# A change to a kernel

A Trainium2 kernel in Tile. Each change is traced through the code before it is run; then its result is given, and at the end why.

## The inputs

From the reference program:

~~~python
D_MODEL = 1024
BATCH = 1
SEQ = 256
DEPTH = 1
MEM_LEN = 256
SSM_WIDTH = 512
SSM_GROUP = 16
SSM_GROUPS = SSM_WIDTH // SSM_GROUP
SSM_STATE = 64
DSA_HEADS = 8
DSA_HEAD_DIM = 64
IDX_HEADS = 4
IDX_DIM = 64
IDX_TOPK_MAX = 256
Q_BLOCK = 128
MEM_HEADS = 4
MEM_HEAD_DIM = 128
N_BRANCHES = 3
ROPE_THETA = 10000.0
N_GROUPS = 4
EXPERTS_PER_GROUP = 8
N_EXPERTS = N_GROUPS * EXPERTS_PER_GROUP
TOP_K_EXPERTS = 2
EXPERT_FF = 512
EPS = 1e-6
IN_SPLITS = (SSM_WIDTH, DSA_HEADS * DSA_HEAD_DIM, DSA_HEAD_DIM, DSA_HEAD_DIM, IDX_HEADS * IDX_DIM, IDX_DIM, IDX_HEADS, MEM_HEADS * MEM_HEAD_DIM, N_BRANCHES * D_MODEL)
IN_COLS = sum(IN_SPLITS)
F32 = jnp.float32
DEPTH_2 = 2
SWA_HEADS = 8
SWA_KV_HEADS = 2
SWA_HEAD_DIM = 64
SWA_WINDOW = 128
SWA_BLOCK = 128
GLA_HEADS = 4
GLA_DK = D_MODEL // 2 // GLA_HEADS
GLA_DV = D_MODEL // GLA_HEADS
GLA_GATE_RANK = 16
GLA_TAU = 16.0
GLA_CHUNK = 64
D_FF = 2816
SWA_Q_W = SWA_HEADS * SWA_HEAD_DIM
SWA_KV_W = SWA_KV_HEADS * SWA_HEAD_DIM
def setup_inputs(seed=0):
    out = dict(first_inputs(seed))
    for name, value in second_inputs(seed + 1).items():
        if name != "x":
            out[name + "_2"] = value
    return out
def setup_inputs(seed=0):
    import zlib
    import numpy as np
    out = dict(_drawn_inputs(seed))
    spreads = {}
    factors = {'g_mem': 2.828,
     'lam_re': 8.0,
     'g_q': 3.005,
     'g_k': 4.494,
     'g_qm': 4.674,
     'g_km': 3.171,
     'b_group': 3.103,
     'b_expert': 3.42,
     'ffn1_norm_2': 4.233,
     'mix_norm_2': 3.057,
     'swa_q_norm_2': 8.0,
     'swa_k_norm_2': 8.0,
     'swa_sinks_2': 4.661,
     'gla_gate_bias_2': 2.988,
     'gla_out_norm_2': 6.419,
     'ffn2_norm_2': 5.13}
    for name, (base, spread) in spreads.items():
        noise = np.random.default_rng([zlib.crc32(name.encode()), seed]).standard_normal(out[name].shape)
        drawn = base * np.exp(spread * noise) if base else spread * noise
        out[name] = __import__('jax').numpy.asarray(drawn.astype(out[name].dtype))
    for name, factor in factors.items():
        out[name] = (out[name] * factor).astype(out[name].dtype)
    return out
~~~

## The kernel

This version passes the check below. Parts that the changes do not touch are left out, as marked.

~~~python
import math
from contextlib import ExitStack
import numpy as np
import concourse.bass as bass
import concourse.tile as tile
from concourse import mybir
F32 = mybir.dt.float32
F32R = mybir.dt.float32r
BF = mybir.dt.bfloat16
I32 = mybir.dt.int32
AF = mybir.ActivationFunctionType
OP = mybir.AluOpType
AX = mybir.AxisListType
PS = bass.MemoryType.PSUM
D = 1024
T = 256
KD = D // 128
EPS = 1e-6
NEG = -1e30
# ... lines 20 to 26 left out
def cols(w):
    k, n = w.shape
    return w.reshape(k // 128, 128, n // 128, 128).transpose(1, 2, 0, 3).reshape(128, n // 128 * k)
def rows(w):
    k, n = w.shape
    return w.reshape(k // 128, 128, n).transpose(1, 0, 2).reshape(128, k // 128 * n)
# ... lines 33 to 37 left out
CONSTS = {
    "cbase": [("ident", 128), ("ones32", 32), ("selb", 32), ("pick1", 1), ("pick4", 4), ("pick8", 8), ("mhalf", 32),
              ("halfpi", 1), ("inv", 1), ("rmat", 640)],
    "cmoe": [("desc", 32), ("slots", 32), ("before", 128), ("ones", 128)],
    "cblk2": [("one", 1), ("cos2", 256), ("sin2", 256), ("bandf", 384)],
}
def pack_consts(c):
    return {n: np.concatenate([c[k].reshape(128, -1) for k, _ in v], 1) for n, v in CONSTS.items()}
# ... lines 46 to 58 stand in the diff
        p2 = self.ps[:, T:]
        for t in range(2):
            nc.tensor.matmul(p2[:, t * n:(t + 1) * n], part[:nr, t * 128:(t + 1) * 128], self.pick[:nr, :n],
                             start=t == 0, stop=True, skip_group_check=True)
        ms = pool.tile([128, 2, n], F32, name="rs_ms", tag="rs_ms", bufs=4)
        fl = lambda t: t.rearrange("p a b -> p (a b)")
        if N is None:
            nc.vector.tensor_scalar(fl(ms), p2[:, :2 * n], 1.0 / self.width, EPS, op0=OP.mult, op1=OP.add)
        else:
            nc.vector.scalar_tensor_tensor(ms, p2[:, :2 * n].rearrange("p (a b) -> p a b", a=2), 1.0 / self.width,
                                           N.r2.to_broadcast([128, 2, n]), op0=OP.mult, op1=OP.mult)
            nc.vector.tensor_scalar(fl(ms), fl(ms), EPS, None, op0=OP.add)
        r = out if out is not None else pool.tile([128, 2, n], F32, name="rs_r", tag="rs_r", bufs=4)
        nc.gpsimd.tensor_tensor(r, ms, K.mhalf[:, :2 * n].rearrange("p (a b) -> p a b", a=2), op=OP.pow)
        if N is not None:
            nc.vector.tensor_mul(r, r, N.r.to_broadcast([128, 2, n]))
# ... lines 75 to 77 left out
class Pair:
    def __init__(self, make, name, n, per=4):
        self.per = per
# ... lines 81 to 85 left out
    def chunks(self, i, c, w, s=slice(None)):
        c, k = c // self.per, c % self.per
        return self.t[c][:, k:k + w, i, s]
def half(b, i):
    return b[:, i * T:(i + 1) * T]
def two(b):
    return b.rearrange("p (c t) -> p c t", t=T)
def flat(t):
    return t.rearrange("p c t -> p (c t)")
class Ctx:
    def __init__(self, ctx, nc, tc, d, dbg):
        self.ctx, self.nc, self.tc, self.d, self.dbg_hook = ctx, nc, tc, d, dbg
        self.n = 0
        self.pc = ctx.enter_context(tc.tile_pool(name="consts", bufs=1))
        self.pw = ctx.enter_context(tc.tile_pool(name="wts", bufs=1))
        self.pn = ctx.enter_context(tc.tile_pool(name="norms", bufs=1))
        self.ps = ctx.enter_context(tc.tile_pool(name="psum", bufs=1, space=PS))
        self.unit, self.piece_no, self.more, self.turn, self.loads = None, 0, (None, 0), -1, []
# ... lines 104 to 108 left out
    def bank(self, tag="at"):
        return self.ps.tile([128, 512], F32, name="bk_" + tag, tag=tag, bufs=BANKS[tag])
# ... lines 111 to 132 left out
        self.more, self.turn = (pool, n), -1
    def slot(self, dt):
        return self.pw.tile([128, 2048], dt, name="slot", tag="slot", bufs=N_SLOTS)
# ... lines 136 to 138 left out
    def piece(self):
        nc = self.nc
        u, half = divmod(self.piece_no, 2)
# ... lines 142 to 146 left out
        hi, lo = w[:, :1024], w[:, 1024:]
# ... lines 148 to 158 left out
    def wide(self, bank, w, wsl, h, k, first, last):
        nc = self.nc
        whi, wlo = w
        kw = dict(skip_group_check=True)
        nc.tensor.matmul(bank, whi[:, wsl], h.both(k).rearrange("p a t -> p (a t)"), start=first, stop=False, **kw)
        nc.tensor.matmul(half(bank, 0), wlo[:, wsl], h.part(0, k), start=False, stop=last, **kw)
    def split(self, make, src, name):
        n = src.shape[1]
        P = Pair(make, name, n)
        for c in range(n):
            split_from(self, src[:, c:c + 1], P, c, 1)
        return P
    def chunk_mm(self, outs, h, nk):
        for k in range(nk):
            for out, w, off, first in outs:
# ... lines 174 to 180 stand in the diff
        N = Normed()
        if full:
            N.f = (pool or self.pn).tile([128, KD, T], F32, name="hf", tag=htag, bufs=bufs)
        else:
# ... lines 185 to 191 stand in the diff
                else:
                    hi, lo = N.h.part(0, c), N.h.part(1, c)
# ... lines 194 to 209 stand in the diff
    def over_rows(self, N, bank="ss"):
        nc = self.nc
        pb = self.bank(bank)
        for t in range(2):
            nc.tensor.transpose(pb[:, t * 128:(t + 1) * 128], N.r[:, t].to_broadcast([128, 128]), self.ident)
        N.rb = self.pn.tile([128, T], F32, name="rb", tag="rb", bufs=2)
        nc.vector.tensor_copy(N.rb, pb[:, :T])
    def ffn(self, x, g):
        nc = self.nc
# ... lines 219 to 225 stand in the diff
            hid = {}
            down = {}
            def up(f):
                outs = [(self.bank(tag), self.piece()) for tag in ("dn", "ss")]
                for o in [outs] if f == 0 else [outs[:1], outs[1:]]:
                    for k in range(KD):
                        for bk, w in o:
                            self.wide(bk, w, slice(k * 128, (k + 1) * 128), h, k, k == 0, k == KD - 1)
# ... lines 234 to 236 left out
                hi, lo = hp.part(0, 0), hp.part(1, 0)
                with self.tc.high_priority():
                    for i, (bk, _) in enumerate(outs):
                        nc.scalar.copy(gu[:, i], half(bk, 1))
                        nc.vector.tensor_add(gu[:, i], half(bk, 0), gu[:, i])
# ... lines 242 to 271 left out
def pack1(i):
# ... lines 273 to 283 left out
    kv = i["w_mem_kv"][0]
# ... lines 285 to 295 left out
    one = np.ones((64, 1), np.float32)
# ... lines 297 to 312 left out
        self.K, self.pool, self.shape, self.tag, self.bufs = K, pool, shape, tag, bufs
# ... lines 314 to 317 left out
        self.K.nc.vector.tensor_tensor(out, a, b, op=op)
# ... lines 319 to 328 left out
        self.K.nc.vector.scalar_tensor_tensor(out, a, s, b, op0=op0, op1=op1)
# ... lines 330 to 334 left out
def wrap(S, a):
    hi = 0.0019350051879882812
    lo = 0.0019353071795864769 - hi
# ... lines 338 to 348 left out
def setup1(K, pool):
    nc = K.nc
    V = {}
# ... lines 352 to 354 left out
        V[n] = v[:, o:o + w]
# ... lines 356 to 358 left out
class Ssm:
    def __init__(self, K, pool, V):
        self.K, self.pool, self.V = K, pool, V
# ... lines 362 to 407 left out
        K, pool, nc, turn = self.K, self.pool, self.K.nc, self.turn
# ... lines 409 to 420 left out
        nc.scalar.activation(sn, sn, AF.Sin, scale=-TWO_PI)
        nc.scalar.activation(cs, cs, AF.Sin, scale=-TWO_PI, bias=K.halfpi[:, :1])
        self.cs[c], self.sn[c] = cs, sn
    def chunk(self, u, c, yb):
        K, pool, nc = self.K, self.pool, self.K.nc
        for j in range(4):
# ... lines 427 to 429 left out
            for n in range(2):
                nc.tensor.matmul(bk[:, n * T:(n + 1) * T], self.bl[n][p, c], u[p, c], start=n == 0, stop=True,
                                 skip_group_check=True)
# ... lines 433 to 441 left out
            st = pool.tile([128, 2, T], F32, name="st", tag="s2", bufs=K.n["s2"])
# ... lines 443 to 446 left out
            p2 = pool.tile([128, 2, T], F32, name="p2", tag="s2", bufs=K.n["s2"])
# ... lines 448 to 452 left out
        K, nc = self.K, self.K.nc
# ... lines 454 to 460 left out
def rope1(K, pool, V):
# ... lines 462 to 466 left out
    W = Small(K, pool, [128, T], "a1", K.n["a1"])
    pf = W.t()
    nc.vector.tensor_copy(pf, pi)
    ang = wrap(W, W.ts(pf, V["inv"], OP.mult))
# ... lines 471 to 474 left out
    def parts(src, shape, name):
        out = []
        for n, (op, k) in enumerate(((OP.arith_shift_right, 12), (OP.bitwise_and, 4095))):
            t = pool.tile(shape, I32, name="pint", tag="a1", bufs=K.n["a1"])
            nc.vector.tensor_scalar(t, src, k, None, op0=op)
            f = pool.tile(shape, F32, name=f"{name}{n}")
            nc.vector.tensor_copy(f, t)
# ... lines 482 to 499 stand in the diff
        nc.scalar.activation(P[:, i], P[:, i], AF.Copy, scale=Z[:, i:i + 1])
    for i in range(0, nh, 2):
        bk = K.bank("at")
        for n in range(4):
            nc.tensor.transpose(bk[:, n * 128:(n + 1) * 128], P[:, i + n // 2, (n % 2) * 128:(n % 2 + 1) * 128],
# ... lines 505 to 514 stand in the diff
    with last:
        pl = K.pool(last, "b1u", "right")
        pool = K.pool(early, "b1a")
# ... lines 518 to 524 stand in the diff
        u = pl.tile([128, 4, T], F32, name="u")
# ... lines 526 to 532 stand in the diff
        kk, vw = M["a1"]("kk", shape=(128, 1, T)), M["a1"]("vw", shape=(128, 1, T))
        rs = K.rstd(pool, K.selb, K.pick8, 1, 64)
        project(K, h, 1, gained(K, M, kk, V["gkk"], rs))
        rk = rs.result(N)
        kk = kk[:, 0]
        project(K, h, 1, lambda c, w, ps: nc.scalar.copy(vw, ps))
        vw = vw[:, 0]
        bk = K.bank("at")
        for t in range(2):
            nc.tensor.transpose(bk[:, t * 128:(t + 1) * 128], vw[:, t * 128:(t + 1) * 128], K.ident)
        vt = pool.tile([128, 2, 128], F32, name="vt")
        nc.vector.tensor_mul(vt, half(bk, 0).rearrange("p (a b) -> p a b", a=2), N.r.to_broadcast([128, 2, 128]))
        wi = pool.tile([128, 2, 4], F32, name="wi")
        nc.vector.tensor_scalar(wi, vt[:, :, 64:68], 0.5, None, op0=OP.mult)
        kr = keys(K, M, kk, [rk[:, :, :1], N.r], cos1, sin1)
        r8 = pool.tile([128, 2, 1], F32, name="r8")
        nc.vector.tensor_scalar(r8, N.r, 0.125, None, op0=OP.mult)
        qig, qir = M["a2"]("qig"), M["q2"]("qir")
        project(K, h, 2, lambda c, w, ps: nc.scalar.copy(qig[:, c:c + w], ps))
        rotate(K, M, qir, qig, 2, cos1, sin1)
# ... lines 553 to 564 stand in the diff
            for hd in range(1, 4):
                nc.vector.scalar_tensor_tensor(sc, rel[:, hd % 2, hd // 2], wi[:, t, hd:hd + 1], sc, op0=OP.mult,
                                               op1=OP.add)
            ca = M["a1"]("ca")
            nc.vector.tensor_scalar(ca, posr[0], posc[0][:, t:t + 1], 4096.0, op0=OP.subtract, op1=OP.mult)
            nc.vector.scalar_tensor_tensor(ca, posr[1], posc[1][:, t:t + 1], ca, op0=OP.subtract, op1=OP.add)
            nc.vector.tensor_scalar(ca, ca, 0.0, None, op0=OP.is_le)
            pen = M["a1"]("pen")
            nc.vector.tensor_scalar(pen, ca, -1.0, 1e30, op0=OP.add, op1=OP.mult)
            nc.vector.tensor_mul(sc, sc, ca)
            nc.vector.tensor_add(sc, sc, pen)
            isc.append(sc)
            cas.append(ca)
# ... lines 578 to 582 left out
        for t in range(2):
            nc.vector.scalar_tensor_tensor(cas[t], isc[t], -2e38, cas[t], op0=OP.is_le, op1=OP.mult)
            md = pool.tile([128, T], BF, name=f"madd{t}")
            nc.vector.tensor_scalar(md, cas[t], -1.0, 1e30, op0=OP.add, op1=OP.mult)
            madd.append(md)
        qg, qr = M["b4"]("qg"), M["a4"]("qr")
        rs = K.rstd(pool, K.selb, K.pick8, 8, 64)
# ... lines 590 to 597 stand in the diff
        kmg, vm, qmg = M["m4"]("kmg"), M["m4"]("vm", shape=(128, 2, 512)), M["m4"]("qmg")
        rs = K.rstd(pool, K.ones32, K.pick4, 4, 128)
        project(K, hm, 4, gained(K, M, kmg, V["gkm"], rs))
        rkm = rs.result(Nm)
        for c in range(4):
            if c % 2 == 0:
                bk = K.bank("at")
            for t in range(2):
                nc.tensor.transpose(half(bk, c % 2)[:, t * 128:(t + 1) * 128],
                                    rkm[:, t, c:c + 1].to_broadcast([128, 128]), K.ident)
            if c % 2:
                nc.vector.tensor_mul(kmg[:, c - 1:c + 1], kmg[:, c - 1:c + 1], two(bk))
        g = u
        def state_space(c):
            yb = K.bank("ss")
            if c > 1:
                ssm.tables(c)
            ssm.chunk(u, c, half(yb, 0))
            ssm.gelu(u, c, half(yb, 0), g[:, c])
        state_space(0)
        project_tm(K, Nm, vm)
# ... lines 619 to 621 left out
        rs = K.rstd(pool, K.ones32, K.pick4, 4, 128)
        project(K, h, 4, gained(K, M, qmg, V["gqm"], rs))
        rm = pool.tile([128, 2, 4], F32, name="rm")
        nc.vector.tensor_scalar(rm, rs.result(N), 128 ** -0.5, None, op0=OP.mult)
        pair = lambda n, dt=F32R: L["o8"](n, dt, shape=(128, 4, 2, T))
        odh = Pair(pair, "od", 4)
# ... lines 628 to 646 stand in the diff
        for t in range(2):
            ts = slice(t * 128, (t + 1) * 128)
            ob = K.bank("at")
            banks = []
            for hp in range(2):
                bk = K.bank("at")
                for i in range(2):
# ... lines 654 to 661 stand in the diff
        gh = K.split(pair, g, "gp")
        early.close()
        K.ahead = K.pool(ahead, "ahead")
        gth = [L["g8"]("gth") for _ in range(3)]
        for n in range(3):
            project(K, h, KD, gate(K, N, gth[n]))
        mg = gth[0]
        def glu(c, w, ps):
            nc.scalar.activation(ps, ps, AF.Tanh, scale=0.5)
            nc.vector.tensor_scalar(ps, ps, 0.5, 0.5, op0=OP.mult, op1=OP.add)
            nc.vector.tensor_mul(g[:, c:c + w], ps, g[:, c:c + w])
        project_up(K, gh, 4, glu)
        def merge(m, w, ps):
            t = mg[:, m:m + w]
            nc.vector.scalar_tensor_tensor(t, t, 1.0, ps, op0=OP.add, op1=OP.mult)
# ... lines 677 to 685 left out
        project(K, mgh, KD, residual(K, x), lead=True)
# ... lines 687 to 699 left out
    K.wr = K.pc.tile([128, KD, 36], F32, name="wr")
    nc.gpsimd.dma_start(K.wr, K.d["wr"])
    K.rbias = K.pc.tile([128, 36], F32, name="rbias")
    nc.gpsimd.dma_start(K.rbias, K.d["rb"])
    K.consts("cmoe", K.pc, nc.gpsimd)
def moe(K, x):
    nc, tc = K.nc, K.tc
    with ExitStack() as ctx:
# ... lines 708 to 710 left out
        N = K.norm(x, K.vecs1[:, 16:24], full=True)
# ... lines 712 to 714 left out
        bk = K.bank()
# ... lines 716 to 764 left out
        nc.vector.reduce_sum(gg, ge, axis=AX.X)
# ... lines 766 to 775 left out
        M = tt(oh1, oh2, OP.add, (2, 32))
        bk = K.bank()
        nc.tensor.matmul(bk[:, :32], cc["before"], M[:, 0], start=True, stop=True, skip_group_check=True)
        nc.tensor.matmul(bk[:, 32:64], cc["ones"], M[:, 0], start=False, stop=False, skip_group_check=True)
        nc.tensor.matmul(bk[:, 32:64], cc["before"], M[:, 1], start=False, stop=True, skip_group_check=True)
# ... lines 781 to 783 left out
        for gr in range(8):
# ... lines 785 to 792 left out
            def gather(c):
                bk = K.bank()
                for k in range(2):
                    for t in range(2):
                        f = (2 * c + k) * 128
                        nc.tensor.matmul(bk[:, k * 128:(k + 1) * 128], ht[:, t, f:f + 128],
                                         oh[:, t].rearrange("p a b -> p (a b)"), start=k == 0 and t == 0, stop=t == 1,
                                         skip_group_check=True)
# ... lines 801 to 840 left out
            for n in range(2):
# ... lines 842 to 844 left out
                for k in range(KD):
# ... lines 846 to 848 left out
                    for e in range(4):
                        nc.tensor.matmul(b[32 * e:32 * e + 32], xg[:, k, 32 * e:32 * e + 32],
                                         w[:, 512 * e:512 * e + 512], start=k == 0, stop=k == KD - 1,
                                         skip_group_check=True)
# ... lines 853 to 863 left out
            for c in range(0, KD, 2):
# ... lines 865 to 874 left out
                for m in range(2):
                    nc.tensor.matmul(half(bk, m), y[:, (c + m) * 128:(c + m + 1) * 128], wt, start=m == 0, stop=True,
                                     skip_group_check=True)
                nc.vector.tensor_add(x[:, c:c + 2], x[:, c:c + 2], two(bk))
def overflow(K, pool, x, N, Wov, oi):
# ... lines 880 to 882 left out
    with tc.If(flag > 0):
        if True:
# ... lines 885 to 890 left out
            with tc.For_i(0, 8) as gi:
                for e in range(4):
# ... lines 893 to 895 left out
                    for n in range(2):
                        bks = [K.bank("at"), K.bank("at")]
# ... lines 898 to 914 left out
                    for n in range(2):
                        bks = [K.bank("dn"), K.bank("dn")]
                        for k in range(4):
# ... lines 918 to 923 left out
                            for f in range(4):
                                nc.tensor.matmul(bks[f // 2][:, (f % 2) * T:(f % 2 + 1) * T],
                                                 w[:, f * 128:(f + 1) * 128], hid[:, k], start=k == 0 and f % 2 == 0,
                                                 stop=k == 3, skip_group_check=True)
                        for f in range(2):
                            t = pool.tile([128, 2, T], F32, name="ot", tag="ms", bufs=2)
                            nc.vector.tensor_mul(t, bks[f].rearrange("p (c t) -> p c t", t=T),
# ... lines 931 to 937 stand in the diff
        def f(name, dt=F32, shape=shape):
            return pool.tile(list(shape), dt, name=name, tag=tag, bufs=K.n[tag])
        return f
    sizes = {"1": (128, T), "2": (128, 2, T), "4": (128, 4, T), "8": (128, KD, T)}
    return {t: mk(t, sizes[t[-1]]) for t in tags if t[-1] in sizes}
def project(K, h, n, evac, lead=False):
    for c in range(0, n, 2):
        w = min(2, n - c)
        bk = K.bank("dn")
        outs = [(half(bk, i), K.piece(), 0, i == 0) for i in range(w)]
        for o in [outs] if lead and c == 0 else [[v] for v in outs]:
            K.chunk_mm(o, h, KD)
        evac(c, w, two(bk[:, :w * T]))
def project_up(K, o, n, evac):
    for c in range(0, n, 2):
        bk = K.bank("dn")
# ... lines 954 to 957 left out
def project_tm(K, N, dst):
    nc = K.nc
    h = N.h
    bks = [K.bank("dn"), K.bank("dn")]
# ... lines 962 to 972 left out
def split_from(K, src, P, c, w, s=slice(None)):
    hi, lo = P.chunks(0, c, w, s), P.chunks(1, c, w, s)
    K.nc.scalar.copy(hi, src)
    K.nc.vector.tensor_sub(lo, src, hi.bitcast(F32))
# ... lines 977 to 994 left out
        bk = K.bank("at")
        K.nc.tensor.matmul(bk, K.rmat[:, 0], flat(qg[:, c:c + 2]), start=True, stop=True)
        rope(K, out[:, c:c + 2], M["a2"]("rt"), qg[:, c:c + 2], bk, cos, sin)
def keys(K, M, kg, r, cos, sin):
# ... lines 999 to 1003 left out
    kr = M["k2"]("kr")
# ... lines 1005 to 1012 left out
def gla_scores(K, M, pool, qs, kb, b, between):
# ... lines 1014 to 1020 left out
    for lev in range(9):
# ... lines 1022 to 1035 left out
        ps = K.bank("ss")
# ... lines 1037 to 1057 left out
        else:
            for i in range(8):
                a, h = divmod(i, 4)
                for j in range(4):
                    o = a * 128 + j * 32
                    nc.tensor.matmul(ps[32 * j:32 * j + 32, i * 32:(i + 1) * 32], lhs[:, h, o:o + 32],
                                     rhs[:, h, o:o + 32], start=i == 0, stop=True, skip_group_check=True)
            nc.vector.copy_predicated(sub, K.gmask[:, lev - 3, None, :].to_broadcast([128, 8, 32]),
# ... lines 1066 to 1069 left out
    return AD, AXT
def mix(K, x, l):
    nc, tc = K.nc, K.tc
    V = K.vec2[l]
    with ExitStack() as ctx:
# ... lines 1075 to 1081 stand in the diff
        glr = M["g2"]("glr")
        qs, kb = M["g4"]("qs"), M["g4"]("kb")
        def first(c, w, ps):
            nc.vector.tensor_mul(glr[:, 0], ps[:, 0], N.rb)
            if w > 1:
                nc.vector.scalar_tensor_tensor(qs[:, 0], ps[:, 1], 128 ** -0.5, N.rb, op0=OP.mult, op1=OP.mult)
        project(K, h, 2, first, lead=True)
        b = M["g4"]("gb")
        zm, za = M["g4"]("zm"), M["g4"]("za")
        zb = [K.bank("ss"), K.bank("ss")]
        for c in range(4):
            zc = half(zb[c // 2], c % 2)
            nc.tensor.matmul(zc, K.wgg[:, l, c * 128:(c + 1) * 128], glr[:16, 0], start=c % 2 == 0, stop=True,
                             skip_group_check=True)
            nc.vector.tensor_scalar(zm[:, c], zc, V["gbias"][:, c:c + 1], 0.0, op0=OP.add, op1=OP.min)
            nc.scalar.activation(za[:, c], zc, AF.Abs, bias=V["gbias"][:, c:c + 1])
        nc.scalar.activation(za, za, AF.Exp, scale=-1.0)
        nc.scalar.activation(za, za, AF.Ln, bias=K.one[:, :1])
# ... lines 1100 to 1104 left out
        qg, kg, vf = M["a4"]("qg"), M["a1"]("kg", shape=(128, 1, T)), M["a1"]("vf", shape=(128, 1, T))
        rs = K.rstd(pool, K.selb, K.pick8, 8, 64)
        project(K, h, 4, gained(K, M, qg, V["gq"], rs))
        rq = rs.result(N)
        rs = K.rstd(pool, K.selb, K.pick8, 2, 64)
        project(K, h, 1, gained(K, M, kg, V["gk"], rs))
        rk = rs.result(N)
        kg = kg[:, 0]
        project(K, h, 1, lambda c, w, ps: nc.scalar.copy(vf, ps))
        vf = vf[:, 0]
        def swa_setup():
            bk = K.bank("at")
            for t in range(2):
                nc.tensor.transpose(bk[:, t * 128:(t + 1) * 128], vf[:, t * 128:(t + 1) * 128], K.ident)
            va = pool.tile([128, 2, 128], F32, name="va")
            nc.vector.tensor_mul(va, half(bk, 0).rearrange("p (a b) -> p a b", a=2), N.r.to_broadcast([128, 2, 128]))
# ... lines 1121 to 1184 stand in the diff
                st["s"] = swa_setup()
            elif lev in (4, 6):
                swa((lev - 4) // 2, *st["s"])
        AD, AXT = gla_scores(K, M, pool, qs, kb, b, between)
        vb = pool.tile([128, 2, D], F32, name="vb", tag="b8", bufs=K.n["b8"])
        for hv in range(2):
            project_tm(K, N, vb[:, :, hv * 512:(hv + 1) * 512])
        sr = M["b8"]("sr")
        def silu2(c, w, ps):
            t = sr[:, c:c + w]
            nc.vector.tensor_mul(t, ps, row(N, w))
            th = M["g2"]("rth")[:, :w]
            nc.scalar.activation(th, t, AF.Tanh, scale=0.5)
            nc.vector.scalar_tensor_tensor(t, th, 1.0, t, op0=OP.add, op1=OP.mult)
# ... lines 1199 to 1204 stand in the diff
            o = (c % 2) * T
            vs = slice(c * 128, (c + 1) * 128)
            nc.tensor.matmul(bk[:, o:o + 128], vb[:, 0, vs], AD[:, 0, c // 2], start=c % 2 == 0, stop=True,
                             skip_group_check=True)
            nc.tensor.matmul(bk[:, o + 128:o + 256], vb[:, 0, vs], AXT[:, c // 2], start=False, stop=False,
# ... lines 1210 to 1220 stand in the diff
            for t in range(2):
                nc.tensor.transpose(bk[:, t * 128:(t + 1) * 128], ro[:, t, hd:hd + 1].to_broadcast([128, 128]), K.ident)
            nc.vector.scalar_tensor_tensor(og[:, 2 * hd:2 * hd + 2], og[:, 2 * hd:2 * hd + 2], 0.5,
                                           bk[:, None, :T].to_broadcast([128, 2, T]), op0=OP.mult, op1=OP.mult)
        obh = K.split(lambda n, dt: M["b8"](n, dt, shape=(128, 4, 2, T)), og, "obp")
        gth = [M["gt8"]("gth") for _ in range(2)]
        for n in range(2):
            project(K, h, KD, gate(K, N, gth[n]))
        mg = gth[0]
        def merge_a(m, w, ps):
            nc.vector.scalar_tensor_tensor(mg[:, m:m + w], mg[:, m:m + w], 1.0, ps, op0=OP.add, op1=OP.mult)
        project_up(K, oah, KD, merge_a)
        mgh = Pair(lambda n, dt: M["g4"](n, dt, shape=(128, 2, 2, T)), "mgp", KD, 2)
        project(K, obh, KD, merge_last(K, gth[1], mg, mgh))
        project(K, mgh, KD, residual(K, x), lead=True)
# ... lines 1236 to 1239 left out
        K.nc.vector.scalar_tensor_tensor(tm, tm, 1.0, ps, op0=OP.add, op1=OP.mult)
# ... lines 1241 to 1247 left out
        K.nc.scalar.activation(t, t, AF.Tanh, scale=0.5)
# ... lines 1249 to 1255 left out
def pack2(i):
# ... lines 1257 to 1265 left out
    for l in range(2):
# ... lines 1267 to 1282 left out
        out.append(np.zeros((128, 1024), np.float32))
        ffn(i["ffn2_w_gate_2"][l], i["ffn2_w_up_2"][l], i["ffn2_w_down_2"][l])
    return out
_VN2 = [("ffn1", 8), ("mix", 8), ("gq", 1), ("gk", 1), ("sink", 8), ("gbias", 4), ("gout", 8), ("ffn2", 8)]
def vecs2(i):
# ... lines 1288 to 1294 stand in the diff
    return np.concatenate(out, 1)
def consts():
    c = {}
    c["ident"] = np.eye(128, dtype=np.float32)
    p = np.arange(128)
# ... lines 1300 to 1308 left out
    c["mhalf"] = np.full((128, 32), -0.5, np.float32)
# ... lines 1310 to 1314 left out
    sel = [np.zeros((128, 128), np.float32) for _ in range(2)]
# ... lines 1316 to 1326 left out
    band = np.where((rel >= 0) & (rel < 128), 0, NEG).astype(np.float32)
# ... lines 1328 to 1339 left out
def setup2(K, pool):
    nc = K.nc
    K.consts("cblk2", pool, nc.sync)
    K.wgg = K.const("wgg", pool=pool)
    K.gmask = K.const("gmask", I32, pool=pool)
    K.band = pool.tile([128, 384], BF, name="band")
# ... lines 1346 to 1354 left out
    K.vec2[l] = e
# ... lines 1356 to 1367 left out
def setup_consts(K):
    nc = K.nc
    K.vecs1 = K.pc.tile([128, sum(w for _, w in _VN1)], F32, name="v1")
    nc.scalar.dma_start(K.vecs1, K.d["vecs1"])
    K.consts("cbase", K.pc)
    K.vec2 = {}
    load_vecs2(K, K.pc, 0)
    K.rmat = K.rmat.rearrange("p (n m) -> p n m", n=5)
    K.identb = K.pc.tile([128, 128], BF, name="identb")
# ... lines 1377 to 1379 left out
        K = Ctx(ctx, nc, tc, d, dbg)
# ... lines 1381 to 1420 left out
~~~

## The check

Each version is built for the chip and then run in the instruction-level simulator with its race detector on. The run must end, and the outputs must be finite and agree with the reference within bounds. A version can fail by a data race, a semaphore race, a deadlock, NaN or inf, wrong values, a read of memory that it has not written, or a refusal by the build. The simulator fills memory that was never written with NaN and refuses most reads of bytes that still belong to an earlier tile. Tile gives a tile its slot at its first write; tiles of one tag take their slots in the order in which the code first writes them, while other ready work may be reordered; a deadlock over slots is found when the kernel is built.

## Change 1, to the kernel above

~~~diff
--- before.py
+++ after.py
@@ -46,13 +46,20 @@
 class Rstd:
     def __init__(self, K, pool, sel, pick, npick, width, bank):
         self.K, self.pool, self.sel, self.pick, self.np, self.width = K, pool, sel, pick, npick, width
-        self.ps, self.seen = K.bank(bank), set()
+        self.ps, self.seen, self.todo = K.bank(bank), set(), []
     def add(self, slot, squares):
-        self.K.nc.tensor.matmul(self.ps[32 * slot:32 * slot + 32, :T], self.sel, squares, start=slot not in self.seen,
-                                stop=True, skip_group_check=True)
-        self.seen.add(slot)
+        self.todo.append((slot, squares))
+        if len(self.todo) == 4:
+            self.flush()
+    def flush(self):
+        for slot, squares in self.todo:
+            self.K.nc.tensor.matmul(self.ps[32 * slot:32 * slot + 32, :T], self.sel, squares,
+                                    start=slot not in self.seen, stop=True, skip_group_check=True)
+            self.seen.add(slot)
+        self.todo = []
     def result(self, N=None, out=None):
         K, pool, n, nc = self.K, self.pool, self.np, self.K.nc
+        self.flush()
         nr = 32 * len(self.seen)
         part = K.pn.tile([128, T], F32, name="rs_part", tag="n1", bufs=4)
         nc.scalar.copy(part[:nr], self.ps[:nr, :T])
@@ -174,7 +181,7 @@
                 self.mm3(out, w, slice(off + k * 128, off + (k + 1) * 128), h, k, first and k == 0, k == nk - 1)
     def rstd(self, pool, sel, pick, npick, width, bank="at"):
         return Rstd(self, pool, sel, pick, npick, width, bank)
-    def norm(self, x, g, pool=None, htag="h", full=False, squares="pool", bank="ss"):
+    def norm(self, x, g, pool=None, htag="h", full=False, squares="pool", bank="ss", four=None):
         nc = self.nc
         t1 = lambda n: self.pn.tile([128, T], F32, name=n, tag="n1", bufs=4)
         bufs = self.n[htag] if pool else 2
@@ -185,7 +192,10 @@
             N.h = Pair(lambda n, dt: (pool or self.pn).tile([128, 4, 2, T], dt, name=n, tag=htag, bufs=bufs), "hp", KD)
         rs = self.rstd(self.pn, self.ones32, self.pick1, 1, D, bank)
         for c in range(KD):
-            s = t1("sq")
+            if four is None:
+                s = t1("sq")
+            elif c % 4 == 0:
+                s4 = four("sq")
             with self.tc.high_priority():
                 if full:
                     nc.scalar.activation(N.f[:, c], x[:, c], AF.Copy, scale=g[:, c:c + 1])
@@ -194,16 +204,22 @@
                     nc.scalar.activation(hi, x[:, c], AF.Copy, scale=g[:, c:c + 1])
                     nc.vector.scalar_tensor_tensor(lo, x[:, c], g[:, c:c + 1], hi.bitcast(F32), op0=OP.mult,
                                                    op1=OP.subtract)
-                if full and c >= KD - 2:
+                if four is not None:
+                    if c % 4 == 3:
+                        self.square(squares, s4, x[:, c - 3:c + 1])
+                elif full and c >= KD - 2:
                     nc.vector.tensor_mul(s, x[:, c], x[:, c])
-                elif squares == "pool":
-                    nc.gpsimd.tensor_tensor(s, x[:, c], x[:, c], op=OP.mult)
                 else:
-                    nc.scalar.activation(s, x[:, c], AF.Square)
-            rs.add(c % 4, s)
+                    self.square(squares, s, x[:, c])
+            rs.add(c % 4, s if four is None else s4[:, c % 4])
         N.r = self.pn.tile([128, 2, 1], F32, name="nr", tag="nr", bufs=4)
         rs.result(out=N.r)
         return N
+    def square(self, engine, dst, src):
+        if engine == "pool":
+            self.nc.gpsimd.tensor_tensor(dst, src, src, op=OP.mult)
+        else:
+            self.nc.scalar.activation(dst, src, AF.Square)
     def over_heads(self, N):
         N.r2 = self.pn.tile([128, 2, 1], F32, name="nr2", tag="nr", bufs=4)
         self.nc.vector.tensor_mul(N.r2, N.r, N.r)
@@ -219,7 +235,8 @@
         with ExitStack() as ctx:
             pool = self.pool(ctx, "ffn")
             self.more_parts(pool, FFN_PARTS)
-            N = self.norm(x, g, bank="at")
+            N = self.norm(x, g, bank="at",
+                          four=lambda n: pool.tile([128, 4, T], F32, name=n, tag="sq4", bufs=2))
             self.over_rows(N, "at")
             h = N.h
             acc = [self.bank() for _ in range(4)]
@@ -482,18 +499,18 @@
             out.append(f)
         return out
     return cs, sn, parts(pi, [128, T], "posr"), parts(pcol, [128, 2], "posc")
-def attend(K, pool, M, t, banks, rs, values, out, first):
+def attend(K, pool, M, banks, src, mxs, rs, values, out, start):
     nc = K.nc
     nh = 2 * len(banks)
     mx = pool.tile([128, nh], F32, name="mx", tag="st", bufs=6)
     Z = pool.tile([128, nh], F32, name="Z", tag="st", bufs=6)
     P = M["a4"]("P")
     for i, bk in enumerate(banks):
-        nc.vector.reduce_max(mx[:, 2 * i:2 * i + 2], two(bk), axis=AX.X)
+        nc.vector.reduce_max(mxs(mx, i), two(bk), axis=AX.X)
     nc.vector.tensor_mul(mx, mx, rs)
     nc.vector.tensor_scalar(mx, mx, -1.0, None, op0=OP.mult)
     for i in range(nh):
-        nc.scalar.activation(P[:, i], half(banks[i // 2], i % 2), AF.Exp, bias=mx[:, i:i + 1],
+        nc.scalar.activation(P[:, i], src(i), AF.Exp, bias=mx[:, i:i + 1],
                              scale=rs[:, i:i + 1], accum_out=Z[:, i:i + 1])
     nc.vector.reciprocal(Z, Z)
     for i in range(nh):
@@ -505,10 +522,10 @@
                                 K.ident)
         pt = pool.tile([128, 4, 128], F32, name="pt", tag="pt", bufs=2)
         (nc.scalar.copy if i % 4 else nc.vector.tensor_copy)(flat(pt), bk)
-        for n in range(4):
-            hd, st = i + n // 2, n % 2
-            nc.tensor.matmul(out(hd), values(hd, st), pt[:, n], start=first and hd == 0 and st == 0, stop=st == 1,
-                             skip_group_check=True)
+        for st in range(2):
+            for j in range(2):
+                nc.tensor.matmul(out(i + j), values(i + j, st), pt[:, 2 * j + st], start=start(i + j) and st == 0,
+                                 stop=st == 1, skip_group_check=True)
 def block1(K, x, ahead):
     nc, tc = K.nc, K.tc
     early, keys_, last = (ExitStack() for _ in range(3))
@@ -518,7 +535,7 @@
         poolb = K.pool(keys_, "b1b")
         M = {**tiles(K, pool, TAGS_A), **tiles(K, poolb, TAGS_B)}
         V = setup1(K, pool)
-        N = K.norm(x, V["mix"], squares="act")
+        N = K.norm(x, V["mix"], squares="act", four=M["a4"])
         K.over_rows(N)
         K.over_heads(N)
         h = N.h
@@ -526,7 +543,7 @@
         project(K, h, 4, lambda c, w, ps: nc.vector.tensor_mul(u[:, c:c + w], ps, row(N, w)), lead=True)
         mt = M["b8"]("memt")
         nc.sync.dma_start(mt, K.d["memt"])
-        Nm = K.norm(mt, V["mem"], poolb, "b8", squares="act")
+        Nm = K.norm(mt, V["mem"], poolb, "b8", squares="act", four=M["a4"])
         hm = Nm.h
         K.over_heads(Nm)
         cos1, sin1, posr, posc = rope1(K, poolb, V)
@@ -553,12 +570,13 @@
         madd, isc, cas = [], [], []
         for t in range(2):
             rel = M["b4"]("rel", shape=(128, 2, 2, T))
-            for hh in range(2):
-                p = slice(64 * hh, 64 * hh + 64)
-                bk = K.bank("at")
-                for c in range(2):
+            bks = [K.bank("at"), K.bank("at")]
+            for c in range(2):
+                for hh, bk in enumerate(bks):
+                    p = slice(64 * hh, 64 * hh + 64)
                     nc.tensor.matmul(half(bk, c), qir[p, c, t * 128:(t + 1) * 128], kr[p, 1], start=c == 0, stop=True,
                                      skip_group_check=True)
+            for hh, bk in enumerate(bks):
                 nc.scalar.activation(rel[:, hh], two(bk), AF.Relu, scale=r8[:, t])
             sc = M["a1"]("isc")
             nc.vector.tensor_scalar(sc, rel[:, 0, 0], wi[:, t, 0:1], None, op0=OP.mult)
@@ -590,8 +608,8 @@
         project(K, h, 4, gained(K, M, qg, V["gq"], rs))
         rq = rs.result(N)
         rotate(K, M, qr, qg, 4, cos1, sin1)
-        rq8 = pool.tile([128, 2, 2, 4], F32, name="rq8")
-        nc.vector.tensor_scalar(rq8, rq.rearrange("p t (c a) -> p t a c", a=2), 0.125, None, op0=OP.mult)
+        rq8 = pool.tile([128, 2, 8], F32, name="rq8")
+        nc.vector.tensor_scalar(rq8, rq, 0.125, None, op0=OP.mult)
         ssm = Ssm(K, pool, V)
         for c in range(2):
             ssm.tables(c)
@@ -628,19 +646,20 @@
         for t in range(2):
             ts = slice(t * 128, (t + 1) * 128)
             ob = K.bank("at")
-            for hh in range(2):
-                p = slice(64 * hh, 64 * hh + 64)
-                banks = []
-                for cp in range(2):
-                    bk = K.bank("at")
+            ps = [slice(64 * hh, 64 * hh + 64) for hh in range(2)]
+            for cp in range(2):
+                banks = [K.bank("at") for _ in range(2)]
+                for bk in banks:
                     nc.tensor.matmul(bk, K.identb, madd[t][:, None, :].to_broadcast([128, 2, T]), start=True,
                                      stop=False, skip_group_check=True)
-                    for i in range(2):
+                for i in range(2):
+                    for bk, p in zip(banks, ps):
                         nc.tensor.matmul(half(bk, i), qr[p, 2 * cp + i, ts], kr[p, 0], start=False, stop=True,
                                          skip_group_check=True)
-                    banks.append(bk)
-                attend(K, pool, M, t, banks, rq8[:, t, hh], lambda c, st: vt[:, st, :64],
-                       lambda c: ob[p, c * 128:(c + 1) * 128], True)
+                attend(K, pool, M, banks, lambda n: half(banks[n % 2], n // 2), lambda mx, i: mx[:, i::2],
+                       rq8[:, t, 4 * cp:4 * cp + 4], lambda n, st: vt[:, st, :64],
+                       lambda n: ob[ps[n % 2], (2 * cp + n // 2) * 128:(2 * cp + n // 2 + 1) * 128],
+                       lambda n: cp == 0 and n < 2)
             split_from(K, ob.rearrange("p (c t) -> p c t", c=4), odh, 0, 4, ts)
             state_space(1 + t)
         omh = Pair(pair, "om", 4)
@@ -654,8 +673,9 @@
                     nc.tensor.matmul(half(bk, i), qmg[:, 2 * hp + i, ts], kmg[:, 2 * hp + i], start=i == 0, stop=True,
                                      skip_group_check=True)
                 banks.append(bk)
-            attend(K, pool, M, t, banks, rm[:, t], lambda hd, st: vm[:, st, hd * 128:(hd + 1) * 128],
-                   lambda hd: ob[:, hd * 128:(hd + 1) * 128], True)
+            attend(K, pool, M, banks, lambda n: half(banks[n // 2], n % 2), lambda mx, i: mx[:, 2 * i:2 * i + 2],
+                   rm[:, t], lambda hd, st: vm[:, st, hd * 128:(hd + 1) * 128],
+                   lambda hd: ob[:, hd * 128:(hd + 1) * 128], lambda hd: hd == 0)
             split_from(K, ob.rearrange("p (c t) -> p c t", c=4), omh, 0, 4, ts)
             if t == 0:
                 state_space(3)
@@ -931,7 +951,7 @@
                                                  wb[:, None, :].to_broadcast([128, 2, T]))
                             c = 4 * n + 2 * f
                             nc.vector.tensor_add(x[:, c:c + 2], x[:, c:c + 2], t)
-MIX_TAGS = {"g1": 4, "g2": 2, "g4": 7, "a1": 4, "a2": 2, "k2": 1, "a4": 4, "p2": 1, "b8": 3, "gt8": 2}
+MIX_TAGS = {"g2": 2, "g4": 7, "a1": 4, "a2": 2, "k2": 1, "a4": 4, "p2": 1, "b8": 3, "gt8": 2}
 def tiles(K, pool, tags):
     K.n.update(tags)
     def mk(tag, shape):
@@ -1075,7 +1095,7 @@
         pool = K.pool(ctx, "mix")
         K.more_parts(pool, MIX_PARTS)
         M = tiles(K, pool, MIX_TAGS)
-        N = K.norm(x, V["mix"])
+        N = K.norm(x, V["mix"], four=M["g4"])
         K.over_rows(N)
         K.over_heads(N)
         h = N.h
@@ -1121,64 +1141,74 @@
             qr = M["a4"]("qr")
             rotate(K, M, qr, qg, 4, K.cos2, K.sin2)
             kr = keys(K, M, kg, [rk[:, :, v:v + 1] for v in range(2)], K.cos2, K.sin2)
-            rq8 = pool.tile([128, 2, 2, 4], F32, name="rq8")
-            nc.vector.tensor_scalar(rq8, rq.rearrange("p t (c a) -> p t a c", a=2), 0.125, None, op0=OP.mult)
+            rq8 = pool.tile([128, 2, 8], F32, name="rq8")
+            nc.vector.tensor_scalar(rq8, rq, 0.125, None, op0=OP.mult)
             return va, qr, kr, rq8
         oah = Pair(lambda n, dt: M["a4"](n, dt, shape=(128, 2, 2, T)), "oap", 4, 2)
-        def swa(hh, va, qr, kr, rq8):
-            p = slice(64 * hh, 64 * hh + 64)
+        def swa(cp, va, qr, kr, rq8):
+            ps = [slice(64 * hh, 64 * hh + 64) for hh in range(2)]
             b0 = K.bank("at")
             nc.tensor.matmul(b0, K.identb, K.band[:, None, 256:].to_broadcast([128, 4, 128]), start=True, stop=False,
                              skip_group_check=True)
             b1 = [K.bank("at"), K.bank("at")]
-            for cp in range(2):
-                nc.tensor.matmul(b1[cp], K.identb, K.band[:, None, :256].to_broadcast([128, 2, 256]), start=True,
+            for hh in range(2):
+                nc.tensor.matmul(b1[hh], K.identb, K.band[:, None, :256].to_broadcast([128, 2, 256]), start=True,
                                  stop=False, skip_group_check=True)
             mx = pool.tile([128, 2, 4], F32, name="mx", tag="st", bufs=6)
-            for c in range(4):
-                nc.tensor.matmul(b0[:, c * 128:(c + 1) * 128], qr[p, c, :128], kr[p, c // 2, :128], start=False,
-                                 stop=True, skip_group_check=True)
-                nc.tensor.matmul(half(b1[c // 2], c % 2), qr[p, c, 128:], kr[p, c // 2], start=False, stop=True,
+            def first(i, hh):
+                n = 2 * i + hh
+                nc.tensor.matmul(b0[:, n * 128:(n + 1) * 128], qr[ps[hh], 2 * cp + i, :128], kr[ps[hh], cp, :128],
+                                 start=False, stop=True, skip_group_check=True)
+            def second(i, hh):
+                nc.tensor.matmul(half(b1[hh], i), qr[ps[hh], 2 * cp + i, 128:], kr[ps[hh], cp], start=False, stop=True,
                                  skip_group_check=True)
+            for i in range(2):
+                first(i, 0)
+                second(i, 1)
+                second(i, 0)
+                first(i, 1)
             nc.vector.reduce_max(mx[:, 0], b0.rearrange("p (c s) -> p c s", c=4), axis=AX.X)
-            for cp in range(2):
-                nc.vector.reduce_max(mx[:, 1, 2 * cp:2 * cp + 2], two(b1[cp]), axis=AX.X)
+            for hh in range(2):
+                nc.vector.reduce_max(mx[:, 1, hh::2], two(b1[hh]), axis=AX.X)
             es = pool.tile([128, 2, 4], F32, name="es", tag="st", bufs=6)
             Z = pool.tile([128, 2, 4], F32, name="Z", tag="st", bufs=6)
-            sink = V["sink"][:, 4 * hh:4 * hh + 4]
+            sink = V["sink"][:, 4 * cp:4 * cp + 4]
             sinkb = sink[:, None, :].to_broadcast([128, 2, 4])
-            nc.vector.tensor_mul(mx, mx, rq8[:, :, hh])
+            rs = rq8[:, :, 4 * cp:4 * cp + 4]
+            nc.vector.tensor_mul(mx, mx, rs)
             nc.vector.tensor_tensor(mx, mx, sinkb, op=OP.max)
             nc.vector.tensor_sub(es, sinkb, mx)
             nc.scalar.activation(es, es, AF.Exp)
             nc.vector.tensor_scalar(mx, mx, -1.0, None, op0=OP.mult)
             P0, P1 = M["p2"]("P0", shape=(128, 4, 128)), M["a4"]("P1")
-            for c in range(4):
-                for qt, P, src in ((0, P0, b0[:, c * 128:(c + 1) * 128]), (1, P1, half(b1[c // 2], c % 2))):
-                    nc.scalar.activation(P[:, c], src, AF.Exp, bias=mx[:, qt, c:c + 1],
-                                         scale=rq8[:, qt, hh, c:c + 1], accum_out=Z[:, qt, c:c + 1])
+            for n in range(4):
+                for qt, P, src in ((0, P0, b0[:, n * 128:(n + 1) * 128]), (1, P1, half(b1[n % 2], n // 2))):
+                    nc.scalar.activation(P[:, n], src, AF.Exp, bias=mx[:, qt, n:n + 1],
+                                         scale=rs[:, qt, n:n + 1], accum_out=Z[:, qt, n:n + 1])
             nc.vector.tensor_add(Z, Z, es)
             nc.vector.reciprocal(Z, Z)
-            for cp in range(2):
-                ob = K.bank("at")
-                for i in range(2):
-                    c = 2 * cp + i
-                    nc.vector.tensor_scalar(P0[:, c], P0[:, c], Z[:, 0, c:c + 1], None, op0=OP.mult)
-                    nc.vector.tensor_scalar(P1[:, c], P1[:, c], Z[:, 1, c:c + 1], None, op0=OP.mult)
+            ob = K.bank("at")
+            kv = slice(64 * cp, 64 * cp + 64)
+            for i in range(2):
+                pts = []
+                for hh in range(2):
+                    n = 2 * i + hh
+                    nc.vector.tensor_scalar(P0[:, n], P0[:, n], Z[:, 0, n:n + 1], None, op0=OP.mult)
+                    nc.vector.tensor_scalar(P1[:, n], P1[:, n], Z[:, 1, n:n + 1], None, op0=OP.mult)
                     bk = K.bank("at")
-                    nc.tensor.transpose(bk[:, :128], P0[:, c], K.ident)
-                    nc.tensor.transpose(bk[:, 128:256], P1[:, c, :128], K.ident)
-                    nc.tensor.transpose(bk[:, 256:384], P1[:, c, 128:], K.ident)
-                    pt = pool.tile([128, 384], F32, name="pt", tag="pt", bufs=2)
-                    (nc.scalar.copy if i else nc.vector.tensor_copy)(pt, bk[:, :384])
-                    kv = slice(64 * cp, 64 * cp + 64)
+                    nc.tensor.transpose(bk[:, :128], P0[:, n], K.ident)
+                    nc.tensor.transpose(bk[:, 128:256], P1[:, n, :128], K.ident)
+                    nc.tensor.transpose(bk[:, 256:384], P1[:, n, 128:], K.ident)
+                    pt = pool.tile([128, 384], F32, name="pt", tag="pt", bufs=4)
+                    (nc.scalar.copy if hh else nc.vector.tensor_copy)(pt, bk[:, :384])
+                    pts.append(pt)
+                for p, pt in zip(ps, pts):
                     nc.tensor.matmul(half(ob, i)[p], va[:, 0, kv], pt[:, :T], start=i == 0, stop=False,
                                      skip_group_check=True)
+                for p, pt in zip(ps, pts):
                     nc.tensor.matmul(half(ob, i)[p, 128:], va[:, 1, kv], pt[:, T:], start=False, stop=True,
                                      skip_group_check=True)
-                hi, lo = (oah.chunks(i, 2 * cp, 2)[p] for i in range(2))
-                nc.scalar.copy(hi, two(ob)[p])
-                nc.vector.tensor_sub(lo, two(ob)[p], hi.bitcast(F32))
+            split_from(K, two(ob), oah, 2 * cp, 2)
         st = {}
         def between(lev):
             if lev == 2:
@@ -1199,6 +1229,7 @@
         project(K, h, KD, silu2)
         og = M["b8"]("og")
         rs = K.rstd(pool, K.ones32, K.pick4, 4, 256)
+        so = [M["g4"]("sqo") for _ in range(2)]
         for c in range(KD):
             if c % 2 == 0:
                 bk = K.bank("ss")
@@ -1210,11 +1241,13 @@
                              skip_group_check=True)
             nc.tensor.matmul(bk[:, o + 128:o + 256], vb[:, 1, vs], AD[:, 1, c // 2], start=False, stop=True,
                              skip_group_check=True)
-            s = M["g1"]("sqo")
-            nc.scalar.activation(s, half(bk, c % 2), AF.Square)
+            if c % 2:
+                nc.scalar.activation(so[c // 4][:, c % 4 - 1:c % 4 + 1], two(bk), AF.Square)
             nc.vector.scalar_tensor_tensor(og[:, c], half(bk, c % 2), V["gout"][:, c:c + 1], sr[:, c], op0=OP.mult,
                                            op1=OP.mult)
-            rs.add(c // 2, s)
+        for i in range(2):
+            for hd in range(4):
+                rs.add(hd, so[hd // 2][:, 2 * (hd % 2) + i])
         ro = rs.result()
         for hd in range(4):
             bk = K.bank("ss")
@@ -1288,7 +1321,7 @@
     col = lambda v: v.reshape(-1, 128).T
     out = []
     for l in range(2):
-        s = i["swa_sinks_2"][l].reshape(4, 2).T.reshape(1, 8)
+        s = i["swa_sinks_2"][l].reshape(1, 8)
         out += [col(i["ffn1_norm_2"][l]), col(i["mix_norm_2"][l]), np.tile(i["swa_q_norm_2"][l], 2)[:, None],
                 np.tile(i["swa_k_norm_2"][l], 2)[:, None], np.tile(s, (128, 1)), col(i["gla_gate_bias_2"][l]),
                 col(i["gla_out_norm_2"][l]), col(i["ffn2_norm_2"][l])]
~~~

### Trace

1. Hunks in order.
- `Rstd`: `add` queues; `flush` issues matmuls four at a time into `self.ps`.
- `norm`: argument `four`, tile `s4` [128,4,T], helper `square`.
- `ffn`: tag `sq4`, bufs 2.
- `attend`: callbacks `src`, `mxs`, `start`; output matmuls reordered.
- `block1` norms: squares from tag `a4`.
- Indexer: two `at` banks, `c` outer, `hh` inner.
- `rq8` becomes [128,2,8].
- DSA loop: `cp` outer, one bank per `hh`, `ob` written in both partition halves.
- Memory `attend`: callbacks only.
- `MIX_TAGS`: `g1` removed; `mix` norm uses `g4`.
- `swa`: indexed by `cp`; `first` and `second`; one `ob`; `pt` bufs 4; `split_from`.
- GLA output: two `g4` tiles `so`; `rs.add` moved after the loop.
- `vecs2`: sinks in natural order.

2. Does a queued matmul read `s4` before it is written? At c=0,1,2 `rs.add` only appends. At c=3 `self.square(squares, s4, x[:, 0:4])` is traced before `rs.add(3, ...)`, which makes `len(self.todo) == 4` and flushes slots 0..3 with `start=True`. At c=4 a new `s4` is made, written at c=7 from `x[:, 4:8]`, and flushed with `start=False`. Each slot writes partitions 32·slot..32·slot+31, one quadrant. The Trainium skill, PSUM — Partial Sum Buffer, says a first matmul clears the bits only on the quadrants it writes, so the four groups stay independent. `result` calls `self.flush()` before `nr = 32 * len(self.seen)`, so callers with one add (`rk`) get the right `nr`.

3. Does deferral exhaust a tag? The `moe` norm has `four=None`: four `sq` tiles of tag `n1`, bufs 4, are live at c=3, and their readers follow at once. Tiles 5..8 take those slots after the flush; `rs_part` is ninth and needs only a slot freed by the second flush. Four fit four exactly. For `gained`, `project(K, h, 4, ...)` holds squares of two evacuations until the flush. The body of `gained` is left out. If the squares are `a2` (count 2 in `MIX_TAGS`), two tiles suffice; this cannot be confirmed.

4. Norm tiles on `a4` and `g4`. `s4` is first written at c=3, released after the flush, and the second is written at c=7. In `mix` no other `g4` tile precedes them. At `Nm` in `block1` the printed code holds no long-lived `a4` tile. `so` takes two `g4` slots of 7, with `qs`, `kb`, `b`, `zm`, `za` earlier; what `gla_scores` returns on that tag is left out. Space: `sq4` adds 2×4096 = 8 KiB to `ffn`; `mix` gains 2×1536 = 3072 bytes on `pt` and loses 4×1024 = 4096 on `g1`. The `ffn` total cannot be formed.

5. Indexer. Bank hh gets c=0 with `start=True` in half 0, then c=1 in half 1, whose bits are clear, so it overwrites. Rows 0..63 write `bks[0]` only, rows 64..127 write `bks[1]` only. No bank sees two row tiles.

6. DSA heads. Old layout `"p t (c a) -> p t a c"` gives head = 2c+hh. New: n = 2i+hh, `rq8` index 4cp+n = 2(2cp+i)+hh, matching `qr[p, 2 * cp + i]`. `src(n) = half(banks[n % 2], n // 2)` is bank hh, half i. `mx[:, i::2]` for bank 0 gives n=0,2, for bank 1 n=1,3, consistent. Output for cp=1, n=3: partitions 64..127, columns 384..511, chunk 3.

7. Accumulation in DSA `ob`. cp=0, pair (0,1): st=0 starts n=0 on quadrants 0,1 and n=1 on quadrants 2,3; st=1 adds. Pair (2,3) and cp=1 write new columns with clear bits, then add. These matmuls contract over all 128 rows, so they are column tiles only. Live `at` banks are `ob`, two score banks and a transpose bank, as before. In memory attention, head 0 starts at st=0, head 1 overwrites columns 128..255, and both add at st=1 with no start between them.

8. `swa` values. `kr[ps[hh], cp]` equals the old `c // 2` for c = 2cp+i. `sink` index 4cp+n is the natural head index, matching the new `reshape(1, 8)`. `ob`: i=0 starts on each partition half, columns 0..255, then adds at 128..255; i=1 overwrites 256..511, then adds at 384..511. All of `ob` is written before `split_from`. `oah.chunks(i, 2 * cp, 2)` with `per` 2 picks tile cp, k=0. `pts` holds two `pt` tiles of four. Each `bk` is freed by its copy. The values agree.

9. `swa` banks: do two row tiles write one bank? Before, one call used a single `p`, so `b0` and `b1` saw the full-height `identb` matmul and one 64-row tile. Now the TensorE sequence is:
- i=0: `first(0,0)` rows 0..63 → `b0[:, 0:128]`; `second(0,1)` rows 64..127 → `b1[1]`; `second(0,0)` rows 0..63 → `b1[0]`; `first(0,1)` rows 64..127 → `b0[:, 128:256]`.
- i=1: `first(1,0)` rows 0..63 → `b0[:, 256:384]`; then `b1[1]`, `b1[0]`; `first(1,1)` rows 64..127 → `b0[:, 384:512]`.
`b1[hh]` sees only row tile hh. `b0` is a single PSUM tile written by both row tiles on all 128 partitions.

10. Is anything ordering those writes? Within one i, `first(i,0)` and `first(i,1)` are separated by a matmul of each row tile. Across the loop edge, `first(0,1)` (rows 64..127) is followed directly by `first(1,0)` (rows 0..63), both into `b0`, same quadrants, 128 columns each. The Trainium skill, TensorE: Matmul & The Clock Gate, states that matmuls start and end in program order but that those on different row groups run concurrently, about 4 ns apart. The Trainium skill, PSUM — Partial Sum Buffer, states that different row tiles may not access one bank at once, that software must synchronise them, and that disjoint columns do not help. Their column ranges 128..255 and 256..383 are disjoint, so no data dependency links them, and Tile gives two TensorE instructions queue order only, which does not cover row tiles. No line adds a wait. This is a PSUM bank conflict, met in `swa(0)` at `lev` 4 of the first `mix`.

11. GLA squares. c=1 writes `so[0][:, 0:2]`, c=3 `so[0][:, 2:4]`, c=5 and c=7 fill `so[1]`; `two(bk)` is complete at odd c. The adds read chunk 4(hd//2)+2(hd%2)+i = 2hd+i into slot hd, the old `c // 2` mapping. The first flush starts all four slots, the second adds. ScalarE and VectorE on `bk` are serialised by Tile as a same-bank pair of two engines.

12. Weighing. Steps 2 and 5 to 8 and 11 close on printed lines. Steps 3 and 4 leave a slot deadlock or lack of space possible at build, on unseen lines only. Step 10 stands on printed lines: adjacent matmuls of two row tiles into `b0` with no semaphore, in program order on every schedule. The forecast is a data race on `b0` in `swa`; a pass would need the detector to accept queue order there.

Verdict before the run: it fails with a data race (chance of passing: 36 in 100).

### Result

The version failed with a data race.

~~~text
PsumBankConflict: PSUM bank conflict (core 0): PE WRITE(bk_at_8882) and the earlier PE WRITE(bk_at_8882) both use PSUM bank 7, partitions 0-31, and nothing orders them: the earlier instruction is PE instruction #4976 and engine PE is only synchronized with PE instructions through #4955. PSUM collision: two Tensor Engine matmuls from different row tiles (stationary operands at SBUF partitions 0 and 64, tiling mode 64x128) write the same PSUM bank quadrant (partitions 0-127 and 0-127) without ordering. The PE array runs different row tiles of one tiling mode concurrently; on trn2 this is NRT error 1004 (PSUM_COLLISION) at 4 or more fp32 columns per matmul and silently wrong sums at 1-2 columns.
Prior Instruction I-8889 :  PE Matmult out=[dt.float32@bk_at_8882_set:[[512, 128], [1, 128]]] in=[dt.float32@kr_8788_set:[[512, 64], [1, 128]], dt.float32@qr_8769_set:[[1024, 64], [1, 128]]] start_tensor_calc=False stop_tensor_calc=True tile_size=(64, 128) tile_position=(0, 0) 
Current Instruction I-8892 :  PE Matmult out=[dt.float32@bk_at_8882_set+128:[[512, 128], [1, 128]]] in=[dt.float32@kr_8788_set+32768:[[512, 64], [1, 128]], dt.float32@qr_8769_set+65536:[[1024, 64], [1, 128]]] start_tensor_calc=False stop_tensor_calc=True tile_size=(64, 128) tile_position=(64, 0) 
~~~

## Trying a fix

Steps 9 and 10 found this fault. `bk_at_8882` is `b0`, in bank 7. I-8889 is `first(0, 0)`, tile position (0, 0); I-8892 is `first(0, 1)`, position (64, 0), offset +128. The reported pair thus lies inside i=0. A repair needs one bank per row tile.

~~~diff
--- before.py
+++ after.py
@@ -1148,15 +1148,14 @@
         def swa(cp, va, qr, kr, rq8):
             ps = [slice(64 * hh, 64 * hh + 64) for hh in range(2)]
-            b0 = K.bank("at")
-            nc.tensor.matmul(b0, K.identb, K.band[:, None, 256:].to_broadcast([128, 4, 128]), start=True, stop=False,
-                             skip_group_check=True)
+            b0 = [K.bank("at"), K.bank("at")]
             b1 = [K.bank("at"), K.bank("at")]
             for hh in range(2):
+                nc.tensor.matmul(half(b0[hh], 0), K.identb, K.band[:, None, 256:].to_broadcast([128, 2, 128]),
+                                 start=True, stop=False, skip_group_check=True)
                 nc.tensor.matmul(b1[hh], K.identb, K.band[:, None, :256].to_broadcast([128, 2, 256]), start=True,
                                  stop=False, skip_group_check=True)
             mx = pool.tile([128, 2, 4], F32, name="mx", tag="st", bufs=6)
             def first(i, hh):
-                n = 2 * i + hh
-                nc.tensor.matmul(b0[:, n * 128:(n + 1) * 128], qr[ps[hh], 2 * cp + i, :128], kr[ps[hh], cp, :128],
+                nc.tensor.matmul(b0[hh][:, i * 128:(i + 1) * 128], qr[ps[hh], 2 * cp + i, :128], kr[ps[hh], cp, :128],
                                  start=False, stop=True, skip_group_check=True)
             def second(i, hh):
@@ -1168,6 +1167,6 @@
                 second(i, 0)
                 first(i, 1)
-            nc.vector.reduce_max(mx[:, 0], b0.rearrange("p (c s) -> p c s", c=4), axis=AX.X)
             for hh in range(2):
+                nc.vector.reduce_max(mx[:, 0, hh::2], half(b0[hh], 0).rearrange("p (c s) -> p c s", c=2), axis=AX.X)
                 nc.vector.reduce_max(mx[:, 1, hh::2], two(b1[hh]), axis=AX.X)
             es = pool.tile([128, 2, 4], F32, name="es", tag="st", bufs=6)
@@ -1183,5 +1182,6 @@
             P0, P1 = M["p2"]("P0", shape=(128, 4, 128)), M["a4"]("P1")
             for n in range(4):
-                for qt, P, src in ((0, P0, b0[:, n * 128:(n + 1) * 128]), (1, P1, half(b1[n % 2], n // 2))):
+                for qt, P, src in ((0, P0, b0[n % 2][:, n // 2 * 128:(n // 2 + 1) * 128]),
+                                   (1, P1, half(b1[n % 2], n // 2))):
                     nc.scalar.activation(P[:, n], src, AF.Exp, bias=mx[:, qt, n:n + 1],
                                          scale=rs[:, qt, n:n + 1], accum_out=Z[:, qt, n:n + 1])
~~~

Each score bank now takes one 64-row tile: `b0[hh]` and `b1[hh]`. Columns and heads agree in the matmuls, `mx[:, 0, hh::2]` and the exponentials. Four `at` banks are live instead of three. `ffn` holds four in `acc`, so four slots very likely exist, and the transposes and `ob` come after the score reads. The risks are an `at` bank held by unseen `gla_scores` lines, and a hidden space or value fault. Chance of passing: 77 in 100.

The patched version passed the check.

The run confirms that `b0[hh]` and `b1[hh]`, one row tile each, pass the check and that four `at` score banks fit; it was not run on a chip. The patch cures the fault and adds no wait. It gives up one more `at` slot while the scores are live. "A repair needs one bank per row tile" is too strict: a wait between the row tiles would also order the writes.

## Why change 1 failed

The rule comes from the message and from the PSUM page that step 10 cites: matmuls of different row tiles of one tiling mode must not write one PSUM bank and quadrant without ordering.

The original kernel was safe because each `swa` call used a single `p`.

Where two such matmuls overlap on a chip, the message gives error 1004: 128 columns exceed its threshold of 4. The adjacent `first(0, 1)` and `first(1, 0)` are the likeliest to overlap (not run).

The trace in hindsight. Step 9 decided it: `b0` is one PSUM tile written by both row tiles. Step 12's "on every schedule" is unsupported: Tile may reorder ready work, so the adjacency is known only for the order in which the code issues the matmuls. Step 10 rested the finding on a later pair, `first(0,1)` then `first(1,0)`, and set aside the pair "separated by a matmul of each row tile". The message reports that separated pair, so the intervening matmuls did not count as ordering. Steps 3 and 4 rested on left-out lines (`gained`, `gla_scores`, the `ffn` total). The failing version already built and ran, which settles their slot and space doubts, and the patched version fits with its fourth score bank. The patched version keeps the lines closed in steps 2, 5, 6, 7 and 11. Step 10's "first `mix`" is likely; the message fixes only cp = 0.

To carry over. When a loop reorder makes matmuls with stationary operands at different start partitions share a call, list the row tiles that write each PSUM tile. Two row tiles of one tiling mode in one bank and quadrant need separate tiles, or a wait or an explicit drain between them, and neither disjoint columns nor matmuls of that mode placed between them order the writes.
